# A change to a kernel

A Trainium2 kernel in Tile. Each change is traced through the code before it is run; then its result is given, and at the end why.

## The inputs

From the reference program:

~~~python
D_MODEL = 2048
BATCH = 1
SEQ = 256
DEPTH = 1
CHUNK = 64
D_MIX = D_MODEL
D_LRU = D_MIX // 2
D_POOL = D_MIX - D_LRU
LRU_HEADS = 16
LRU_HEAD_DIM = D_LRU // LRU_HEADS
CONV_WIDTH = 4
LRU_C = 8.0
POOL_WINDOWS = (2, 4, 8, 16)
POOL_GROUPS = len(POOL_WINDOWS)
POOL_GROUP_DIM = D_POOL // POOL_GROUPS
D_FF = ((8 * D_MODEL + 3 * 256 - 1) // (3 * 256)) * 256
N_MOD = 6
EPS = 1e-6
RET_HEADS = 4
RET_HEAD_DIM = 256
RET_WIDTH = RET_HEADS * RET_HEAD_DIM
RET_CHUNK = 128
RET_ROPE_THETA = 10000.0
MOBA_HEADS = 8
MOBA_HEAD_DIM = 128
MOBA_WIDTH = MOBA_HEADS * MOBA_HEAD_DIM
MOBA_BLOCK = 256
MOBA_TOPK = 3
MOBA_Q_CHUNK = 64
ROPE_THETA = 500000.0
ROT_DIM = MOBA_HEAD_DIM // 4
D_FF_2 = 5632
CONV_WIDTH_2 = 3
IN_SIZES = (RET_WIDTH, RET_WIDTH, RET_WIDTH, RET_WIDTH,
            MOBA_WIDTH, MOBA_WIDTH, MOBA_WIDTH,
            D_MODEL, D_MODEL)
IN_TOTAL = sum(IN_SIZES)
_drawn_inputs = setup_inputs
def setup_inputs(seed=0):
    out = dict(first_inputs(seed))
    for name, value in second_inputs(seed + 1).items():
        if name != "x":
            out[name + "_2"] = value
    return out
def setup_inputs(seed=0):
    import zlib
    import numpy as np
    out = dict(_drawn_inputs(seed))
    spreads = {}
    factors = {'g_norm_mix': 3.073,
     'b_conv': 3.804,
     'b_rg_a': 8.0,
     'b_rg_i': 8.0,
     'g_norm_ffn': 3.075,
     'ret_norm_w_2': 3.356,
     'conv_b_2': 8.0}
    for name, (base, spread) in spreads.items():
        noise = np.random.default_rng([zlib.crc32(name.encode()), seed]).standard_normal(out[name].shape)
        drawn = base * np.exp(spread * noise) if base else spread * noise
        out[name] = __import__('jax').numpy.asarray(drawn.astype(out[name].dtype))
    for name, factor in factors.items():
        out[name] = (out[name] * factor).astype(out[name].dtype)
    return out
~~~

## The kernel

This version passes the check below. Parts that the changes do not touch are left out, as marked.

~~~python
import math
from collections import deque
from contextlib import ExitStack
import numpy as np
import concourse.bass as bass
import concourse.tile as tile
from concourse import mybir
from concourse._compat import with_exitstack
P = 128
T = 256
D = 2048
KT = D // P
F = mybir.dt.float32
R = mybir.dt.float32r
AF = mybir.ActivationFunctionType
OP = mybir.AluOpType
EPS = 1e-6
NH = 44
# ... lines 19 to 25 stand in the diff
def _vec_layout():
    n = 0
    for name, cols in (("b_ada", 96), ("g_norm_mix", 16), ("g_norm_ffn", 16), ("g_norm_final", 16),
                       ("attn_norm_w_2", 16), ("ffn_norm_w_2", 16), ("final_norm_w_2", 16),
                       ("w_conv", 32), ("b_conv", 8), ("b_rg_a", 8), ("b_rg_i", 8),
                       ("lru_lambda", 8), ("ls_pool", 8), ("ret_norm_w_2", 8),
                       ("conv_w_2", 264), ("conv_b_2", 88)):
        VEC[name] = (n, cols)
        n += cols
    return n
# ... lines 36 to 47 stand in the diff
        ada.append(SH2 * 16 + k)
    def some_ada(n=1):
# ... lines 50 to 71 stand in the diff
    for part, (h0, h1) in enumerate(PARTS):
        for j in range(h0, h1):
            if j < PROG:
                continue
            w(("w", "gate1", j, col_chunk("w_ffn_gate", j)))
            some_ada()
# ... lines 78 to 84 stand in the diff
    for h in range(8):
        w(("w", "mq", h, col_chunk(W, 32 + h)))
    for h in range(8):
        w(("w", "mk", h, col_chunk(W, 40 + h)))
    for nb in range(2):
        for k0 in range(0, KT, 4):
# ... lines 91 to 100 left out
    for m in range(16 + AHEAD):
# ... lines 102 to 104 left out
        if m >= AHEAD:
            mm = m - AHEAD
            w(("w", "ups", mm, [("w_ret_up_2", k, mm) for k in range(8)] + [("w_moba_up_2", k, mm) for k in range(8)]))
    for m in range(16):
        w(("w", "out2", m, col_chunk("w_out_2", m)))
    for part, (h0, h1) in enumerate(PARTS):
# ... lines 111 to 117 stand in the diff
class Tiles:
    def __init__(self, kern, name, hl):
        self.kern, self.name, self.hl, self.units, self.done = kern, name, hl, {}, set()
        self.per = 2 if hl else 4
    def unit(self, i):
        if i not in self.units:
            shape, dt = ([P, 2, 2 * T], R) if self.hl else ([P, 4, T], F)
            self.units[i] = self.kern.unit(shape, dt, self.name)
        return self.units[i]
    def put(self, k, done=True):
        if done:
            self.done.add(k)
        return self.unit(k // self.per)[:, k % self.per]
    def __getitem__(self, k):
        while k not in self.done:
            self.kern.advance()
        return self.unit(k // self.per)[:, k % self.per]
    def pair(self, k, parts=P):
        self[k], self[k + 1]
        return self.unit(k // self.per)[:parts, k % self.per:k % self.per + 2]
class Kernel:
    def __init__(self, ctx, tc, ins, out):
        self.tc, self.nc, self.ins, self.out = tc, tc.nc, ins, out
        self.plan = make_plan()
        pool = lambda name, bufs, **k: ctx.enter_context(tc.tile_pool(name=name, bufs=bufs, **k))
# ... lines 143 to 152 stand in the diff
        ctx.enter_context(tc.manual_schedule())
        self.banks = [psum.tile([P, 512], F, name=f"bank{i}") for i in range(8)]
# ... lines 155 to 160 stand in the diff
    def tmp(self, n=T, name="tmp"):
        return (self.tmps if n <= T else self.tmps2).tile([P, n], F, tag="tmp", name=name)
    def hl(self, name):
        return Tiles(self, name, True)
    def f32(self, name):
        return Tiles(self, name, False)
# ... lines 167 to 175 stand in the diff
        return b
    def v(self, name, i=None, n=1):
        o, c = VEC[name]
        if i is None:
            return self.vec[:, o:o + c]
        return self.vec[:, o + i:o + i + n]
    def mm(self, out, lhsT, rhs, start, stop):
        self.nc.tensor.matmul(out, lhsT, rhs, start=start, stop=stop, skip_group_check=True)
    def later(self, n, *stages, when=None):
        def run():
            if when is not None and not when():
                self.push(1, run)
                return
            stages[0]()
            if len(stages) > 1:
                self.later(1, *stages[1:])
        self.push(n, run)
# ... lines 193 to 195 left out
    def advance(self):
        assert self.pending
        self.now += 1
        self.run_due()
    def run_due(self):
        while True:
            due = sorted((p for p in self.pending if p[0] <= self.now), key=lambda p: p[:2])
            if not due:
                return
            self.pending = [p for p in self.pending if p[0] > self.now]
            for p in due:
# ... lines 207 to 216 stand in the diff
            t = self.raws.tile([P, D], F, tag="raw", name="raw")
            nc.sync.dma_start(t, self.ins["ada"][self.ada_n])
            self.ada_n += 1
        elif it[0] == "keep":
            t = [self.unit([P, 8, P], name=it[1]) for _ in range(2)]
# ... lines 222 to 224 left out
        else:
            t = self.raws.tile([P, D], F, tag="raw", name="raw")
            nc.sync.dma_start(t, self.ins["ws"][self.w_n])
            self.w_n += 1
        self.loaded[n] = t
    def run(self):
# ... lines 231 to 238 stand in the diff
                raw = self.loaded.pop(n)
                for i in range(2):
# ... lines 241 to 276 stand in the diff
        self.pump()
        getattr(self, "s_" + it[1])(it[2], half, wh, wl, it[3])
    def prod2(self, bank, wh, wl, x, start, stop):
        self.mm(bank, wh, x, start, False)
        self.mm(bank[:, T:], wl, x[:, :T], False, stop)
    def prod3(self, acc, wh, wl, x, start, stop):
        self.mm(acc, wh, x[:, :T], start, False)
        self.mm(acc, wh, x[:, T:], False, False)
        self.mm(acc, wl, x[:, :T], False, stop)
    def col_group(self, X, half, wh, wl, tiles, three, *stages, when=None):
        if half == 0:
            self.cur = self.main_bank()
        b = self.cur
        for s in range(8):
            k = tiles[half * 8 + s][1]
            first, last = half == 0 and s == 0, half == 1 and s == 7
            if three:
                self.prod3(b[:, :T], wh[:, s], wl[:, s], X(k), first, last)
            else:
                self.prod2(b, wh[:, s], wl[:, s], X(k), first, last)
        if half == 1:
# ... lines 298 to 311 stand in the diff
            y = get(False)
            if scale is None:
                nc.scalar.copy(y[:, :T], src())
            else:
                nc.scalar.activation(y[:, :T], src(), AF.Copy, scale=scale)
        def lo():
            y = get(True)
            if scale is None:
                nc.vector.tensor_sub(y[:, T:], src(), y[:, :T].bitcast(F))
            else:
                nc.vector.scalar_tensor_tensor(y[:, T:], src(), scale, y[:, :T].bitcast(F), op0=OP.mult, op1=OP.subtract)
        return hi, lo
    def accumulate(self, acc, sq, first):
        if first:
            self.nc.gpsimd.tensor_copy(acc, sq)
        else:
            self.nc.gpsimd.tensor_add(acc, acc, sq)
    def new_acc(self):
        return self.accs.tile([P, T], F, tag="acc", name="acc")
# ... lines 331 to 335 left out
    def rsqrt_stages(self, src, scale, y, cols=2):
# ... lines 337 to 349 left out
    def spread_stages(self, cols, out):
        nc = self.nc
        st = {}
# ... lines 353 to 356 left out
        def product():
            st["b"] = self.side_bank()
            for j in range(2):
                self.mm(st["b"][:, j * P:(j + 1) * P], self.ones, st["d"][j], j == 0, True)
        def copy():
            nc.scalar.copy(out, st["b"][:, :T])
        return diag, product, copy
    def norm_factor(self, n, acc):
        self.rb_ready = False
        st = {}
        y = self.tin(2, "vy")
        def sums():
            st["s"] = self.token_sums(acc)
        def ready():
            self.rb_ready = True
        one, two = self.rsqrt_stages(lambda: st["s"], 1.0 / D, y)
        diag, product, copy = self.spread_stages(y, self.rb)
        self.later(n, sums, one, lambda: (two(), diag()), product, lambda: (copy(), ready()))
    def has_rb(self):
        return self.rb_ready
    def started(self):
        nc, ins, cs = self.nc, self.ins, self.consts
        self.vec = cs.tile([P, NVEC], F, name="vec")
# ... lines 380 to 387 stand in the diff
        for i in range(2):
# ... lines 389 to 395 stand in the diff
        for c in self.cact:
            nc.scalar.activation(c, c, AF.Silu)
        self.b1 = cs.tile([P, 32], F, name="b1")
        self.gs = cs.tile([P, 16], F, name="gs")
        self.sh = cs.tile([P, 16], F, name="sh")
        self.gt = cs.tile([P, 16], F, name="gt")
# ... lines 402 to 404 left out
        nc.vector.tensor_scalar(self.b1[:, :16], self.v("b_ada", SC1 * 16, 16), 1.0, None, op0=OP.add)
        nc.vector.tensor_scalar(self.b1[:, 16:], self.v("b_ada", SC2 * 16, 16), 1.0, None, op0=OP.add)
        self.X = self.hl("X")
        def squares(k0):
            for k in range(k0, k0 + 8):
                sq = self.tmp()
                nc.scalar.activation(sq, self.x[:, k], AF.Square)
                self.accumulate(self.acc, sq, k == 0)
        def consts():
# ... lines 414 to 416 left out
        self.acc = self.new_acc()
# ... lines 418 to 420 left out
    def log_sigmoid_stages(self):
# ... lines 422 to 438 left out
        def last():
# ... lines 440 to 445 left out
    def ada_done(self, i):
        nc = self.nc
        mod, k = divmod(i, 16)
        if mod in (SH1, SH2):
# ... lines 450 to 453 left out
            sc = SC1 if mod == SH1 else SC2
            o = 0 if mod == SH1 else 16
            g = self.v("g_norm_mix" if mod == SH1 else "g_norm_ffn", k)
            nc.vector.scalar_tensor_tensor(self.gs[:, k:k + 1], self.mod[:, sc * 16 + k:sc * 16 + k + 1],
                                           self.b1[:, o + k:o + k + 1], g, op0=OP.add, op1=OP.mult)
# ... lines 459 to 468 stand in the diff
        def one():
            t = self.tmp()
            nc.gpsimd.tensor_mul(t, self.x[:, k], self.rb)
            nc.scalar.activation(t, t, AF.Identity, scale=self.gs[:, k:k + 1], bias=self.sh[:, k:k + 1])
            y = X.put(k)
# ... lines 474 to 502 stand in the diff
        while d < w:
            o = bufs[i % 2]
            nc.gpsimd.tensor_add(o[:, :, d:], src[:, :, d:], src[:, :, :T - d])
            nc.gpsimd.tensor_copy(o[:, :, :d], src[:, :, :d])
            src = o
            d *= 2
# ... lines 509 to 538 stand in the diff
            self.mm(b[:, T:], self.w_gates[1][:, t], st["y"], False, True)
        def acts():
            b = st["g"]
            tr, ti, t2 = self.tmp(), self.tmp(), self.tmp()
            nc.scalar.activation(tr, b[:, :T], AF.Tanh, scale=0.5, bias=self.hb[:, t:t + 1])
            nc.scalar.activation(ti, b[:, T:], AF.Tanh, scale=0.5, bias=self.hb[:, 8 + t:9 + t])
            lp, ln = self.l4[:, t:t + 1], self.l4[:, 8 + t:9 + t]
            a = self.la.put(t)
            nc.scalar.activation(a, tr, AF.Exp, scale=lp, bias=lp)
            nc.scalar.activation(t2, tr, AF.Tanh, scale=ln, bias=ln)
# ... lines 549 to 598 stand in the diff
            if k == 0:
                while self.pending:
                    self.advance()
                self.X = self.hl("X")
                self.later(0, *self.modulated_stages(0))
# ... lines 604 to 609 left out
        if k == KT - 1 and half == 1:
            self.hid = self.hl("hid")
            hid = self.hid
            for j in range(PROG):
# ... lines 614 to 617 left out
                def mul(j=j, st=st):
                    nc.vector.tensor_mul(st["g"], self.banks[j][:, T:], st["g"])
                first = (lambda gate=gate, mul=mul: (gate(), mul()),) if j == 0 else (gate, mul)
# ... lines 621 to 623 left out
        hid = self.hid
        return self.split_stages(lambda d: hid.put(j % PARTS[1][0], d), src)
    def s_gate1(self, j, half, wh, wl, tiles):
        if half == 0 and j == PARTS[1][0]:
            self.hid = self.hl("hid")
        st = {}
        def add(b, t):
            self.nc.vector.tensor_add(t, b[:, :T], t)
            st["t"] = t
# ... lines 633 to 637 left out
    def s_up1(self, j, half, wh, wl, tiles):
        st = {}
        def add(b, t):
            self.nc.vector.tensor_add(t, b[:, :T], t)
            self.nc.vector.tensor_mul(t, t, self.sg.pop(j))
            st["t"] = t
        self.col_group(lambda k: self.X[k], half, wh, wl, tiles, False, add, *self.hid_stages(j, lambda: st["t"]),
                       when=lambda: j in self.sg)
    def down(self, half, wh, wl, tiles, part, evac):
        h0, h1 = PARTS[part]
# ... lines 648 to 657 stand in the diff
        def evac(m, b):
            x = self.x[:, m]
            g = self.gt[:, m:m + 1]
# ... lines 661 to 666 stand in the diff
            if m == 0:
                self.accA, self.accB = self.new_acc(), self.new_acc()
                self.X = self.hl("X")
            X = self.X
            hi, lo = self.split_stages(lambda d: X.put(m, d), lambda: x, self.gw[:, m:m + 1])
            def squares():
                hi()
                for acc, sc in ((self.accA, 1.0), (self.accB, self.v("g_norm_final", m))):
                    sq = self.tmp()
# ... lines 676 to 682 left out
    def load_consts2(self):
# ... lines 684 to 687 left out
        self.mask2 = self.consts.tile([P, T], F, name="mask2")
        nc.scalar.dma_start(self.mask2, self.ins["mask2"])
        self.decay = [self.decays[:, T * h:T * h + T] for h in range(4)]
        self.cosr, self.sinr = self.tabs[:, :T], self.tabs[:, T:2 * T]
        self.mcos, self.msin = self.tabs[:32, 2 * T:3 * T], self.tabs[:32, 3 * T:]
    def between(self, n):
        nc = self.nc
        self.rb_ready = False
        st = {}
# ... lines 697 to 715 left out
        def end():
            cc()
            ca()
            nc.vector.tensor_mul(self.cosr, self.cosr, self.rb)
            nc.vector.tensor_mul(self.sinr, self.sinr, self.rb)
            self.rb_ready = True
        def final(k):
# ... lines 723 to 729 stand in the diff
            setattr(self, name, self.f32(name))
        q = getattr(self, name)
        def evac(b, t):
            nc.vector.tensor_add(t, b[:, :T], t)
            nc.vector.tensor_mul(q.put(h), t, self.rb)
            if h % 2:
                self.later(1, *self.moba_rotary(q, h - 1))
        self.col_group(lambda k: self.X[k], half, wh, wl, tiles, False, evac, when=self.has_rb)
    def s_mq(self, *a):
        self.moba_qk("mq", *a)
    def s_mk(self, *a):
# ... lines 741 to 760 stand in the diff
        if half == 0 and k0 == 0:
            self.vb = [self.main_bank(), self.main_bank()]
            if nb == 0:
                setattr(self, name, [self.unit([P, 1024], name=name) for _ in range(2)])
        for kk in range(2):
# ... lines 766 to 768 left out
            for j in range(2):
                xh, xl = x[:, j * P:(j + 1) * P], x[:, T + j * P:T + (j + 1) * P]
                self.mm(self.vb[j], xh, w4h, k == 0, False)
                self.mm(self.vb[j], xh, w4l, False, False)
                self.mm(self.vb[j], xl, w4h, False, k == KT - 1)
        if half == 1 and k0 == KT - 4:
            t = getattr(self, name)
            vb = self.vb
# ... lines 777 to 782 stand in the diff
                if nb == 1 and name == "rv":
                    self.rv_ready = True
            self.later(1, evac)
# ... lines 786 to 790 left out
    def moba_head(self, h):
        nc = self.nc
        st = {}
        scale = 128.0 ** -0.5
        parts = ((0, P), (P, 3 * P))
        def scores():
# ... lines 797 to 800 left out
        def exps():
# ... lines 802 to 812 left out
        def normal():
            rs = self.tin(2, "rs")
            s = st["p"]
            nc.vector.reciprocal(rs, st["sm"])
# ... lines 817 to 827 stand in the diff
            self.mm(b[:, :T], v[0], st["pt"][:, :T], True, False)
            self.mm(b[:, P:T], v[1], st["pt"][:, T:3 * P], False, True)
# ... lines 830 to 836 stand in the diff
            setattr(self, name, self.f32(name))
        q = getattr(self, name)
        def evac(b, tt):
            nc.vector.tensor_add(q.put(t), b[:, :T], tt)
        def rotary():
            if t % 2:
# ... lines 843 to 848 left out
                def rest():
                    nc.vector.tensor_sub(x1, x1, s1)
                    nc.vector.tensor_add(x2, x2, s2)
# ... lines 852 to 861 left out
        st = {}
        def evac(b, tt):
            nc.vector.tensor_add(tt, b[:, :T], tt)
            nc.vector.tensor_mul(tt, tt, self.rb)
            st["t"] = tt
# ... lines 867 to 871 left out
    def ret_head(self, h):
        nc = self.nc
        st = {}
# ... lines 875 to 892 left out
        def squares():
            ss = self.tin(2, "ss")
            for i in range(2):
                sq = self.tmp()
# ... lines 897 to 900 left out
        def scaled():
# ... lines 902 to 906 left out
        def turn():
            b = st["t"] = self.side_bank()
            o = st["o"]
            for i in range(2):
                for d in range(2):
                    nc.tensor.transpose(b[:, d * T + i * P:d * T + (i + 1) * P],
                                        o[:, i * T + d * P:i * T + (d + 1) * P], self.ident)
        def gated():
            for d in range(2):
                i = 2 * h + d
                t = self.tmp()
# ... lines 918 to 924 stand in the diff
        g = getattr(self, name)
        st = {}
        def evac(b, t):
            self.nc.vector.tensor_add(t, b[:, :T], t)
            self.nc.vector.tensor_mul(t, t, self.rb)
            st["t"] = t
# ... lines 931 to 945 left out
        src = self.oret if half == 0 else self.omoba
        for s in range(8):
            self.prod2(b, wh[:, s], wl[:, s], src[s], s == 0, s == 7)
        st = {}
# ... lines 950 to 976 left out
        def add(b):
            nc.vector.tensor_add(x, b[:, :T], x)
            nc.vector.tensor_add(x, b[:, T:], x)
        def square():
            hi()
            sq = self.tmp()
            nc.scalar.activation(sq, x, AF.Square)
            self.accumulate(self.acc, sq, m == 0)
            if m == 15:
                self.norm_factor(1, self.acc)
# ... lines 987 to 1001 left out
        cw = lambda j: self.v("conv_w_2", j * 88 + i)
# ... lines 1003 to 1006 left out
    def s_a2(self, j, half, wh, wl, tiles):
        if half == 0 and j in (0, PARTS[1][0]):
            self.hid = self.hl("hid")
        st = {}
        def conv(b, t):
            st["y"] = self.conv2(b, t, j)
# ... lines 1013 to 1016 left out
    def s_b2(self, j, half, wh, wl, tiles):
        st = {}
        def conv(b, t):
            st["y"] = y = self.conv2(b, t, NH + j)
            self.nc.vector.tensor_mul(y, y, self.sg.pop(j))
        self.col_group(lambda k: self.X[k], half, wh, wl, tiles, False, conv, *self.hid_stages(j, lambda: st["y"]),
                       when=lambda: j in self.sg)
    def s_down2(self, info, half, wh, wl, tiles):
        nc = self.nc
        part = info[0]
        def evac(m, b):
            x = self.x[:, m]
# ... lines 1029 to 1040 stand in the diff
        self.down(half, wh, wl, tiles, part, evac)
    def finish(self):
        nc = self.nc
        for q in range(4):
# ... lines 1045 to 1052 stand in the diff
    Kernel(ctx, tc, ins, out).run()
def constants():
    i = np.arange(T, dtype=np.float64)
    c2 = np.zeros((P, 2048), np.float64)
    j = np.arange(P)[:, None]
# ... lines 1058 to 1066 left out
    ang = (pos[:, None] * f[None, :]).astype(np.float32).T.astype(np.float64)
    c2[0:16, 1536:1792] = c2[16:32, 1536:1792] = np.cos(ang)
    c2[0:16, 1792:], c2[16:32, 1792:] = -np.sin(ang), np.sin(ang)
    m = np.where(np.arange(P)[None, :] <= j, 0.0, -1e30)
    mask2 = np.concatenate([np.zeros((P, P)), m], 1)
# ... lines 1072 to 1082 stand in the diff
    plan = make_plan()
    src = {}
    for n in ("w_in", "w_out", "w_ffn_gate", "w_ffn_up", "w_ffn_down", "w_in_2", "w_ret_up_2", "w_moba_up_2",
              "w_out_2", "w_ffn_up_2", "w_ffn_down_2"):
        src[n] = a[n][0]
# ... lines 1088 to 1092 left out
        src[n] = bd.reshape(8 * P, P)
# ... lines 1094 to 1096 left out
    ada = np.empty((96, P, D), f32)
    iw = ia = 0
    for it in plan:
# ... lines 1100 to 1118 left out
    ins = {n: nc.dram_tensor(n, v.shape, mybir.dt.from_np(v.dtype), kind="ExternalInput").ap() for n, v in arrays.items()}
# ... lines 1120 to 1125 left out
~~~

## The check

Each version is built for the chip and then run in the instruction-level simulator with its race detector on. The run must end, and the outputs must be finite and agree with the reference within bounds. A version can fail by a data race, a semaphore race, a deadlock, NaN or inf, wrong values, a read of memory that it has not written, or a refusal by the build. The simulator fills memory that was never written with NaN and refuses most reads of bytes that still belong to an earlier tile. Tile gives a tile its slot at its first write; tiles of one tag take their slots in the order in which the code first writes them, while other ready work may be reordered; a deadlock over slots is found when the kernel is built. The race detector takes semaphore waits and drains, with what follows from them, as order. Queue order serves between TensorE's matmuls and transposes, except in the row-tile case below; on another engine it does not order a compute instruction's write after an earlier compute instruction's read, whatever the distance. It also counts as data races, when nothing orders them, two engines on one PSUM bank and 32-partition quadrant, reads included; two matmuls from different row tiles of one tiling mode into one bank and quadrant; and two Pool instructions in which different Q7 cores both read or both write the same 16 partitions, the cores being counted from each operand's start partition. A wait on an engine's compute instruction covers its earlier compute instructions. Most reads of SBUF or PSUM bytes last written under another tensor's name are refused, padding included.

## Change 1, to the kernel above

~~~diff
--- before.py
+++ after.py
@@ -19,7 +19,8 @@
 PARTS = ((0, 22), (22, 44))
 PROG = 8
 AHEAD = 3
-POOL_SHARE = {"xp": 3, "xr": 3, "gr": 3, "out1": 3, "prog": 3}
+POOL_ORDER = (3, 2, 1, 0)
+POOL_SHARE = {"mix": 3, "xp": 3, "out1": 3, "prog": 3}
 POOL_WINDOWS = (2, 4, 8, 16)
 SH1, SC1, GT1, SH2, SC2, GT2 = range(6)
 VEC = {}
@@ -36,12 +37,12 @@
 NVEC = _vec_layout()
 def col_chunk(w, m, kts=range(KT)):
     return [(w, k, m) for k in kts]
+def down_tiles(w, h0, h1):
+    first = [(w, k, m) for m in range(2) for k in range(h0, h1 - 2)] + [(w, k, m) for m in range(2) for k in (h1 - 2, h1 - 1)]
+    return first + [(w, k, m) for m in range(2, 16) for k in range(h0, h1)]
 def make_plan():
     plan = []
     w = plan.append
-    for k in range(KT):
-        w(("ada", SC1 * 16 + k))
-        w(("ada", SH1 * 16 + k))
     ada = deque([GT1 * 16 + k for k in range(16)])
     for k in range(KT):
         ada.append(SC2 * 16 + k)
@@ -50,22 +51,27 @@
         for _ in range(n):
             if ada:
                 w(("ada", ada.popleft()))
-    w(("keep", "pool", None, [("w_pool", 4 * g + 2 * c + d, 0) for g in range(4) for c in range(2) for d in range(2)]))
-    for m in range(16, 24):
-        w(("w", "xp", m - 16, col_chunk("w_in", m)))
-        some_ada()
-    w(("keep", "gates", None, [("w_rg_a", t, 0) for t in range(8)] + [("w_rg_i", t, 0) for t in range(8)]))
-    for m in range(0, 8):
-        w(("w", "xr", m, col_chunk("w_in", m)))
-        some_ada()
-    for m in range(8, 16):
-        w(("w", "gr", m - 8, col_chunk("w_in", m)))
-        some_ada()
+    for k in range(KT):
+        w(("ada", SC1 * 16 + k))
+        w(("ada", SH1 * 16 + k))
+        if k == KT - 1:
+            w(("keep", "gates", None, [("w_rg_a", t, 0) for t in range(8)] + [("w_rg_i", t, 0) for t in range(8)]))
+        w(("w", "mix", k, [("w_in", k, m) for m in range(16)]))
+    for i, g in enumerate(POOL_ORDER):
+        for c in range(2):
+            w(("w", "xp", 2 * g + c, col_chunk("w_in", 16 + 2 * g + c)))
+            some_ada()
+        if i == 0:
+            w(("keep", "pool", None, [("w_pool", 4 * g + 2 * c + d, 0) for g in range(4) for c in range(2) for d in range(2)]))
+    late = [8 + 2 * g + c for g in POOL_ORDER for c in range(2)]
     for m in range(16):
-        w(("w", "out1", m, col_chunk("w_out", m, list(range(8, 16)) + list(range(8)))))
+        if m < 2:
+            w(("w", "out1", m, [("w_out", k, j) for j in range(2) for k in (late if m else range(8))]))
+        else:
+            w(("w", "out1", m, col_chunk("w_out", m, list(range(8)) + late)))
         some_ada()
     for k in range(KT):
-        some_ada(2 if k >= KT - len(ada) // 2 else 0)
+        some_ada(len(ada) - 2 * (KT - 1 - k))
         w(("w", "prog", k, [("w_ffn_gate", k, j) for j in range(PROG)] + [("w_ffn_up", k, j) for j in range(PROG)]))
     assert not ada
     ada.extend(GT2 * 16 + k for k in range(16))
@@ -78,7 +84,7 @@
             w(("w", "up1", j, col_chunk("w_ffn_up", j)))
             if j < PROG + 4:
                 some_ada()
-        flat = [("w_ffn_down", k, m) for m in range(16) for k in range(h0, h1)]
+        flat = down_tiles("w_ffn_down", h0, h1)
         for c in range(0, len(flat), 16):
             w(("w", "down1", (part, c), flat[c:c + 16]))
     W = "w_in_2"
@@ -111,7 +117,7 @@
         for j in range(h0, h1):
             w(("w", "a2", j, col_chunk("w_ffn_up_2", j)))
             w(("w", "b2", j, col_chunk("w_ffn_up_2", NH + j)))
-        flat = [("w_ffn_down_2", k, m) for m in range(16) for k in range(h0, h1)]
+        flat = down_tiles("w_ffn_down_2", h0, h1)
         for c in range(0, len(flat), 16):
             w(("w", "down2", (part, c), flat[c:c + 16]))
     return plan
@@ -143,10 +149,10 @@
         self.consts = pool("consts", 1)
         self.raws = pool("raws", 4)
         self.whs = pool("whs", 5)
-        self.wls = pool("wls", 5)
+        self.wls = pool("wls", 4)
         self.unit_pool = pool("units", 24)
         self.tmps = pool("tmps", 8)
-        self.tmps2 = pool("tmps2", 2)
+        self.tmps2 = pool("tmps2", 4)
         self.tiny = pool("tiny", 12)
         self.accs = pool("accs", 2)
         psum = pool("psum", 1, space=bass.MemoryType.PSUM)
@@ -155,6 +161,7 @@
         self.main_i = self.side_i = 0
         self.pending = []
         self.side = deque()
+        self.busy = set()
         self.now = self.order = 0
     def unit(self, shape, dtype=F, name="unit"):
         return self.unit_pool.tile(shape, dtype, tag="unit", name=name)
@@ -167,9 +174,14 @@
     def tin(self, n, name="tin"):
         return self.tiny.tile([P, n], F, tag=f"tiny{n}", name=name)
     def main_bank(self):
-        b = self.banks[self.main_i % 5]
+        i = self.main_i % 5
+        while i in self.busy:
+            self.advance()
+        self.busy.add(i)
         self.main_i += 1
-        return b
+        return self.banks[i]
+    def free(self, *banks):
+        self.busy -= {i for i, b in enumerate(self.banks) if any(b is c for c in banks)}
     def side_bank(self):
         b = self.banks[5 + self.side_i % 3]
         self.side_i += 1
@@ -207,10 +219,19 @@
                 p[2]()
     def pump(self):
         if self.side:
-            self.side.popleft()()
+            for f in self.side.popleft():
+                f()
+    def add_side(self, fns, start=0):
+        for i, f in enumerate(fns):
+            while len(self.side) <= start + i:
+                self.side.append([])
+            self.side[start + i].append(f)
+    def fill(self):
+        while self.next_load < len(self.plan) and self.room:
+            self.load(self.next_load)
+            self.room -= self.plan[self.next_load][0] != "keep"
+            self.next_load += 1
     def load(self, n):
-        if n >= len(self.plan):
-            return
         it = self.plan[n]
         nc = self.nc
         if it[0] == "ada":
@@ -231,8 +252,8 @@
         self.loaded, self.ada_n, self.w_n = {}, 0, 0
         self.started()
         halves = deque()
-        for n in range(4):
-            self.load(n)
+        self.next_load, self.room = 0, 4
+        self.fill()
         self.start_work()
         for n, it in enumerate(self.plan):
             if it[0] == "ada":
@@ -241,36 +262,43 @@
                     h = raw[:, i * 1024:(i + 1) * 1024]
                     self.nc.vector.scalar_tensor_tensor(h, h, 1.0, self.cact[i], op0=OP.mult, op1=OP.mult,
                                                         accum_out=self.mod2[:, i, it[1]:it[1] + 1])
-                self.load(n + 4)
+                self.room += 1
+                self.fill()
                 self.ada_done(it[1])
                 if not halves:
                     self.now += 1
                     self.run_due()
             elif it[0] == "keep":
-                self.load(n + 4)
                 setattr(self, "w_" + it[1], self.loaded.pop(n))
             else:
                 raw = self.loaded.pop(n)
                 for half in range(2):
                     wh = self.whs.tile([P, 8, P], R, tag="wh", name="wh")
-                    wl = self.wls.tile([P, 8, P], R, tag="wl", name="wl")
                     src = raw[:, half * 1024:(half + 1) * 1024]
-                    whf, wlf = (a.rearrange("p a b -> p (a b)") for a in (wh, wl))
-                    self.nc.scalar.copy(whf, src)
-                    self.n_half += 1
-                    pool = it[1] in POOL_SHARE and self.n_half % POOL_SHARE[it[1]] == 0
-                    (self.nc.gpsimd if pool else self.nc.vector).tensor_sub(wlf, src, whf.bitcast(F))
-                    if half == 1:
-                        self.load(n + 4)
-                    halves.append((it, half, wh, wl))
+                    self.nc.scalar.copy(wh.rearrange("p a b -> p (a b)"), src)
+                    halves.append([it, half, wh, src])
+                    if len(halves) > 1:
+                        self.low(halves[-2])
                     if len(halves) > 3:
                         self.consume(*halves.popleft())
+        self.low(halves[-1])
         while halves:
             self.consume(*halves.popleft())
         while self.pending:
             self.advance()
         self.finish()
     n_half = 0
+    def low(self, h):
+        it, half, wh, src = h
+        wl = self.wls.tile([P, 8, P], R, tag="wl", name="wl")
+        self.n_half += 1
+        pool = it[1] in POOL_SHARE and self.n_half % POOL_SHARE[it[1]] == 0
+        (self.nc.gpsimd if pool else self.nc.vector).tensor_sub(wl.rearrange("p a b -> p (a b)"), src,
+                                                                wh.rearrange("p a b -> p (a b)").bitcast(F))
+        if half == 1:
+            self.room += 1
+            self.fill()
+        h[:] = [it, half, wh, wl]
     def consume(self, it, half, wh, wl):
         self.now += 1
         self.run_due()
@@ -298,14 +326,14 @@
             self.evac(b, three, *stages, when=when)
     def evac(self, b, three, *stages, when=None):
         if three:
-            self.later(1, lambda: stages[0](b), *stages[1:], when=when)
+            self.later(1, lambda: (stages[0](b), self.free(b)), *stages[1:], when=when)
         else:
             box = []
             def copy():
                 box.append(self.tmp())
                 self.nc.scalar.copy(box[0], b[:, T:])
             self.later(1, copy)
-            self.later(2, lambda: stages[0](b, box[0]), *stages[1:], when=when)
+            self.later(2, lambda: (stages[0](b, box[0]), self.free(b)), *stages[1:], when=when)
     def split_stages(self, get, src, scale=None):
         nc = self.nc
         def hi():
@@ -380,8 +408,7 @@
         self.mod2 = cs.tile([P, 2, 96], F, name="mod2")
         self.mod = cs.tile([P, 96], F, name="mod")
         self.ones = cs.tile([P, P], F, name="ones")
-        self.idents = cs.tile([P, P + 32], F, name="ident")
-        self.ident, self.ident_swap = self.idents[:, :P], self.idents[:, P:]
+        self.ident = cs.tile([P, P], F, name="ident")
         self.rb = cs.tile([P, T], F, name="rb")
         self.x = cs.tile([P, KT, T], F, name="x")
         self.cact = [self.unit([P, 1024], name="cact") for _ in range(2)]
@@ -389,7 +416,7 @@
             nc.scalar.dma_start(self.cact[i], ins["c"][:, i * 1024:(i + 1) * 1024].to_broadcast([P, 1024]))
         nc.scalar.dma_start(self.vec, ins["vec"])
         nc.scalar.dma_start(self.x, ins["x"])
-        nc.scalar.dma_start(self.idents, ins["ident"])
+        nc.scalar.dma_start(self.ident, ins["ident"])
         nc.gpsimd.memset(self.ones, 1.0)
     def start_work(self):
         nc, cs = self.nc, self.consts
@@ -459,10 +486,9 @@
             nc.vector.tensor_add(self.sh[:, k:k + 1], self.mod[:, i:i + 1], self.v("b_ada", i))
             if mod == SH1:
                 self.later(1, *self.modulated_stages(k), when=self.has_rb)
-        elif k == 15 and mod in (GT1, GT2):
-            c = slice(mod * 16, mod * 16 + 16)
-            nc.vector.tensor_add(self.gt, self.mod2[:, 0, c], self.mod2[:, 1, c])
-            nc.vector.tensor_add(self.gt, self.gt, self.v("b_ada", mod * 16, 16))
+        else:
+            nc.vector.tensor_add(self.gt[:, k:k + 1], self.mod2[:, 0, i:i + 1], self.mod2[:, 1, i:i + 1])
+            nc.vector.tensor_add(self.gt[:, k:k + 1], self.gt[:, k:k + 1], self.v("b_ada", i))
     def modulated_stages(self, k):
         nc = self.nc
         X = self.X
@@ -474,29 +500,52 @@
             nc.scalar.copy(y[:, :T], t)
             nc.gpsimd.tensor_sub(y[:, T:], t, y[:, :T].bitcast(F))
         return (one,)
+    def s_mix(self, k, half, wh, wl, tiles):
+        nc = self.nc
+        for s in range(8):
+            self.prod3(self.banks[s][:, half * T:(half + 1) * T], wh[:, s], wl[:, s], self.X[k],
+                       k == 0 and half == 0, k == KT - 1)
+        if k == KT - 1 and half == 1:
+            self.main_i = 0
+            self.xr, self.gel = self.f32("xr"), self.f32("gel")
+            self.ly, self.la, self.lz = (self.f32(n) for n in ("ly", "la", "lz"))
+            self.ylru, self.ypool = self.hl("ylru"), self.hl("ypool")
+            def out():
+                for t in range(8):
+                    nc.vector.tensor_copy(self.xr.put(t), self.banks[t][:, :T])
+                    nc.scalar.activation(self.gel.put(t), self.banks[t][:, T:], AF.Gelu_apprx_tanh)
+            self.later(1, out)
+            for t in range(8):
+                self.later(2 + t, *self.lru_stages(t))
     def s_xp(self, m, half, wh, wl, tiles):
+        g, c = divmod(m, 2)
+        if c == 0 and half == 0:
+            self.win = [None, None]
         def evac(b):
-            g, c = divmod(m, 2)
-            if m == 0:
-                self.win = [self.unit([P, 2, T], name="win") for _ in range(3)]
-                self.cnt = self.consts.tile([P, 4, 2, 16], F, name="cnt")
-                self.nc.scalar.dma_start(self.cnt, self.ins["cnt"])
-                self.ypool = self.hl("ypool")
+            if c == 0:
+                self.win[0] = self.unit([P, 2, T], name="xp")
+                self.win[1] = self.unit([P, 2, 2, T], name="win")
+                if g == POOL_ORDER[0]:
+                    self.cnt = self.consts.tile([P, 4, 2, 16], F, name="cnt")
+                    self.nc.scalar.dma_start(self.cnt, self.ins["cnt"])
             self.nc.scalar.copy(self.win[0][:, c], b[:, :T])
             if c == 1:
                 st = {}
+                win = list(self.win)
                 def windows():
-                    st["p"] = self.windows(g)
+                    st["p"] = self.windows(g, win)
                 def product():
                     st["b"] = self.pool_out(g, st["p"])
-                outs = [self.split_stages(lambda d, i=i: self.ypool.put(i, d), lambda i=i: st["b"][i % 2][:, :T],
+                outs = [self.split_stages(lambda d, i=i: self.ypool.put(i, d), lambda i=i: st["b"][:, i % 2 * T:(i % 2 + 1) * T],
                                           self.v("ls_pool", i)) for i in (2 * g, 2 * g + 1)]
-                self.later(1, windows, product, lambda: [o[0]() for o in outs], lambda: [o[1]() for o in outs])
+                self.later(0, windows)
+                self.later(2, product, lambda: [o[0]() for o in outs],
+                           lambda: ([o[1]() for o in outs], self.free(st["b"])))
         self.col_group(lambda k: self.X[k], half, wh, wl, tiles, True, evac)
-    def windows(self, g):
-        nc = self.nc
-        src = self.win[0]
-        bufs = self.win[1:]
+    def windows(self, g, win):
+        nc = self.nc
+        src = win[0]
+        bufs = [win[1][:, 0], win[1][:, 1]]
         d = 1
         i = 0
         w = POOL_WINDOWS[g]
@@ -509,30 +558,25 @@
             i += 1
         nc.gpsimd.tensor_mul(src[:, :, :16], src[:, :, :16], self.cnt[:, g])
         o = bufs[i % 2]
-        nc.vector.scalar_tensor_tensor(o, src, 1.0 / w, self.win[0], op0=OP.mult, op1=OP.subtract)
+        nc.vector.scalar_tensor_tensor(o, src, 1.0 / w, win[0], op0=OP.mult, op1=OP.subtract)
         return o
     def pool_out(self, g, pooled):
-        bs = []
+        b = self.main_bank()
         for d in range(2):
-            b = self.side_bank()
             for c in range(2):
-                self.mm(b[:, :T], self.w_pool[g // 2][:, 4 * (g % 2) + 2 * c + d], pooled[:, c], c == 0, c == 1)
-            bs.append(b)
-        return bs
-    def s_xr(self, t, half, wh, wl, tiles):
-        nc = self.nc
-        def evac(b):
-            if t == 0:
-                self.ly, self.la, self.lz, self.lu, self.lh = (self.f32(n) for n in ("ly", "la", "lz", "lu", "lh"))
-            y = self.ly.put(t)
+                self.mm(b[:, d * T:(d + 1) * T], self.w_pool[g // 2][:, 4 * (g % 2) + 2 * c + d], pooled[:, c],
+                        d == 0 and c == 0, c == 1)
+        return b
+    def lru_stages(self, t):
+        nc = self.nc
+        st = {}
+        def conv():
+            y, x = self.ly.put(t), self.xr[t]
             cw = lambda j: self.v("w_conv", j * 8 + t)
-            nc.scalar.activation(y, b[:, :T], AF.Identity, scale=cw(3), bias=self.v("b_conv", t))
-            st["b"], st["y"] = b, y
-        def conv():
-            b, y = st["b"], st["y"]
+            nc.vector.tensor_scalar(y, x, cw(3), self.v("b_conv", t), op0=OP.mult, op1=OP.add)
             for j, s in ((2, 1), (1, 2), (0, 3)):
-                nc.vector.scalar_tensor_tensor(y[:, s:], b[:, :T - s], self.v("w_conv", j * 8 + t), y[:, s:],
-                                               op0=OP.mult, op1=OP.add)
+                nc.vector.scalar_tensor_tensor(y[:, s:], x[:, :T - s], cw(j), y[:, s:], op0=OP.mult, op1=OP.add)
+            st["y"] = y
         def product():
             b = st["g"] = self.side_bank()
             self.mm(b[:, :T], self.w_gates[0][:, t], st["y"], True, True)
@@ -549,50 +593,51 @@
             nc.scalar.activation(self.lz.put(t), a, AF.Square)
             st["ti"], st["t2"] = ti, t2
         def rest():
-            z = self.lz[t]
+            z, y = self.lz[t], st["y"]
             nc.vector.scalar_tensor_tensor(z, z, 1.0, st["t2"], op0=OP.add, op1=OP.mult)
-            nc.vector.scalar_tensor_tensor(self.lu.put(t), st["ti"], 1.0, st["y"], op0=OP.add, op1=OP.mult)
+            nc.vector.scalar_tensor_tensor(y, st["ti"], 1.0, y, op0=OP.add, op1=OP.mult)
             if t == 7:
-                self.later(1, self.lru_sqrt)
-        st = {}
-        self.col_group(lambda k: self.X[k], half, wh, wl, tiles, True, evac, conv, product, acts, rest)
-    def lru_sqrt(self):
-        nc = self.nc
-        for q in range(2):
-            z = self.lz.unit(q)
-            nc.scalar.activation(z, z, AF.Sqrt, scale=0.25)
+                self.later(1, *self.lru_end())
+        return conv, product, acts, rest
+    def lru_end(self):
+        nc = self.nc
+        def sqrt():
+            for q in range(2):
+                z = self.lz.unit(q)
+                nc.scalar.activation(z, z, AF.Sqrt, scale=0.25)
         def scan(t):
-            u = self.lu[t]
-            nc.vector.tensor_mul(u, u, self.lz[t])
-            nc.vector.tensor_tensor_scan(self.lh.put(t), self.la[t], u, 0.0, op0=OP.mult, op1=OP.add)
-        self.side.extend((lambda t=t: scan(t)) for t in range(8))
-    def s_gr(self, t, half, wh, wl, tiles):
-        nc = self.nc
-        def evac(b):
-            if t == 0:
-                self.gel = self.f32("gel")
-                self.ylru = self.hl("ylru")
-                self.acc = self.new_acc()
-            nc.scalar.activation(self.gel.put(t), b[:, :T], AF.Gelu_apprx_tanh)
-            if t >= 4:
-                for i in (2 * t - 8, 2 * t - 7):
-                    def mul(i=i):
-                        g = self.gel[i]
-                        nc.vector.tensor_mul(g, g, self.lh[i])
-                    self.later(1, mul, *self.split_stages(lambda d, i=i: self.ylru.put(i, d), lambda i=i: self.gel[i]))
-        self.col_group(lambda k: self.X[k], half, wh, wl, tiles, True, evac)
+            u, z, g = self.ly[t], self.lz[t], self.gel[t]
+            nc.vector.tensor_mul(u, u, z)
+            nc.vector.tensor_tensor_scan(z, self.la[t], u, 0.0, op0=OP.mult, op1=OP.add)
+            nc.vector.tensor_mul(g, g, z)
+            self.later(1, *self.split_stages(lambda d: self.ylru.put(t, d), lambda: g))
+        return (sqrt,) + tuple(lambda q=q: (scan(2 * q), scan(2 * q + 1)) for q in range(4))
     def s_out1(self, m, half, wh, wl, tiles):
         nc = self.nc
-        x = self.x[:, m]
-        def evac(b):
-            nc.vector.scalar_tensor_tensor(x, b[:, :T], self.gt[:, m:m + 1], x, op0=OP.mult, op1=OP.add)
-        def square():
-            sq = self.tmp()
-            nc.scalar.activation(sq, x, AF.Square)
-            self.accumulate(self.acc, sq, m == 0)
-            if m == 15:
-                self.norm_factor(1, self.acc)
-        self.col_group(lambda k: (self.ypool if k >= 8 else self.ylru)[k % 8], half, wh, wl, tiles, True, evac, square)
+        if m == 0 and half == 0:
+            self.acc = self.new_acc()
+        def evac(m, b):
+            x = self.x[:, m]
+            def add():
+                nc.vector.scalar_tensor_tensor(x, b[:, :T], self.gt[:, m:m + 1], x, op0=OP.mult, op1=OP.add)
+                self.free(b)
+            def square():
+                sq = self.tmp()
+                nc.scalar.activation(sq, x, AF.Square)
+                self.accumulate(self.acc, sq, m == 0)
+                if m == 15:
+                    self.norm_factor(1, self.acc)
+            self.later(1, add, square)
+        first, last = 0, 8 + 2 * POOL_ORDER[-1] + 1
+        for s in range(8):
+            _, k, j = tiles[half * 8 + s]
+            if k == first:
+                self.ob[j] = self.main_bank()
+            y = (self.ypool if k >= 8 else self.ylru)[k % 8]
+            self.prod3(self.ob[j][:, :T], wh[:, s], wl[:, s], y, k == first, k == last)
+            if k == last:
+                evac(j, self.ob.pop(j))
+    ob = {}
     def s_prog(self, k, half, wh, wl, tiles):
         nc = self.nc
         if half == 0:
@@ -648,10 +693,10 @@
         for s in range(8):
             _, k, m = tiles[half * 8 + s]
             if k == h0:
-                self.cur = self.main_bank()
-            self.prod2(self.cur, wh[:, s], wl[:, s], self.hid[k - h0], k == h0, k == h1 - 1)
+                self.ob[m] = self.main_bank()
+            self.prod2(self.ob[m], wh[:, s], wl[:, s], self.hid[k - h0], k == h0, k == h1 - 1)
             if k == h1 - 1:
-                evac(m, self.cur)
+                evac(m, self.ob.pop(m))
     def s_down1(self, info, half, wh, wl, tiles):
         nc = self.nc
         part = info[0]
@@ -661,6 +706,7 @@
             def add():
                 nc.vector.scalar_tensor_tensor(x, b[:, :T], g, x, op0=OP.mult, op1=OP.add)
                 nc.vector.scalar_tensor_tensor(x, b[:, T:], g, x, op0=OP.mult, op1=OP.add)
+                self.free(b)
             if part == 0:
                 self.later(1, add)
                 return
@@ -723,7 +769,7 @@
             x = self.x[:, k]
             nc.vector.scalar_tensor_tensor(x, x, self.v("g_norm_final", k), self.ra, op0=OP.mult, op1=OP.mult)
         self.later(n, sums, a1, mid, both, lambda: (pc(), pa()), end,
-                   lambda: self.side.extend((lambda k=k: final(k)) for k in range(KT)))
+                   lambda: self.add_side([lambda k=k: final(k) for k in range(KT)]))
     def moba_qk(self, name, h, half, wh, wl, tiles):
         nc = self.nc
         if h == 0 and half == 0:
@@ -741,20 +787,16 @@
         self.moba_qk("mk", *a)
     def moba_rotary(self, q, h):
         nc = self.nc
-        st = {}
-        def product():
-            st["b"] = self.side_bank()
-            self.mm(st["b"][:32], self.ident_swap, q.pair(h), True, True)
-        def rest():
+        def turn():
             s = self.tmp(2 * T, name="sw")
             sv = s[:32].rearrange("p (a b) -> p a b", a=2)
-            bv = st["b"][:32].rearrange("p (a b) -> p a b", a=2)
             qv = q.pair(h, 32)
             cb = lambda a: a[:, None, :].to_broadcast([32, 2, T])
-            nc.vector.tensor_mul(sv, bv, cb(self.msin))
+            nc.vector.stream_shuffle(sv, qv, [(i + 16) % 32 for i in range(32)])
+            nc.vector.tensor_mul(sv, sv, cb(self.msin))
             nc.vector.tensor_mul(qv, qv, cb(self.mcos))
             nc.vector.tensor_add(qv, qv, sv)
-        return product, rest
+        return (turn,)
     def tok_major(self, name, info, half, wh, wl, tiles):
         nc = self.nc
         nb, k0 = info
@@ -777,6 +819,7 @@
             def evac():
                 for j in range(2):
                     nc.scalar.activation(t[j][:, 512 * nb:512 * nb + 512], vb[j], AF.Copy, scale=self.rc[:, j:j + 1])
+                self.free(*vb)
                 if nb == 1 and name == "mv":
                     for h in range(8):
                         self.moba_head(h)
@@ -817,11 +860,12 @@
             for i, (c0, c1) in enumerate(parts):
                 nc.vector.tensor_scalar(s[:, c0:c1], s[:, c0:c1], rs[:, i:i + 1], None, op0=OP.mult)
         def turn():
-            b = self.side_bank()
+            b = st["t"] = self.side_bank()
             for i in range(3):
                 nc.tensor.transpose(b[:, i * P:(i + 1) * P], st["p"][:, i * P:(i + 1) * P], self.ident)
+        def copy():
             st["pt"] = self.tmp(2 * T, name="pt")
-            nc.scalar.copy(st["pt"][:, :3 * P], b[:, :3 * P])
+            nc.scalar.copy(st["pt"][:, :3 * P], st["t"][:, :3 * P])
         def values():
             b = st["o"] = self.side_bank()
             v = [a[:, h * P:(h + 1) * P] for a in self.mv]
@@ -830,7 +874,7 @@
             if h == 0:
                 self.omoba = self.hl("omoba")
             self.later(1, *self.split_stages(lambda d: self.omoba.put(h, d), lambda: st["o"][:, :T]))
-        self.side.extend((scores, exps, lambda: (normal(), turn()), values))
+        self.add_side((scores, exps, normal, turn, copy, values), 3 * h)
     def ret_qk(self, name, t, half, wh, wl, tiles):
         nc = self.nc
         if t == 0 and half == 0:
@@ -918,7 +962,7 @@
                 nc.vector.scalar_tensor_tensor(t, st["t"][:, d * T:(d + 1) * T], self.v("ret_norm_w_2", i), self.rg[i],
                                                op0=OP.mult, op1=OP.mult)
                 self.later(1, *self.split_stages(lambda d, i=i: self.oret.put(i, d), lambda t=t: t))
-        self.side.extend((scores, decay, values, squares, scaled, turn, gated))
+        self.add_side((scores, decay, values, squares, scaled, turn, gated))
     def gate2(self, name, m, half, wh, wl, tiles):
         if m == 0 and half == 0:
             setattr(self, name, self.f32(name))
@@ -1029,12 +1073,14 @@
             def add():
                 nc.vector.tensor_add(x, b[:, :T], x)
                 nc.vector.tensor_add(x, b[:, T:], x)
+                self.free(b)
             def square():
                 if m == 0:
                     self.acc = self.new_acc()
                 sq = self.tmp()
                 nc.scalar.activation(sq, x, AF.Square)
                 self.accumulate(self.acc, sq, m == 0)
+                nc.scalar.activation(x, x, AF.Copy, scale=self.v("final_norm_w_2", m))
                 if m == 15:
                     self.norm_factor(1, self.acc)
             self.later(1, add, *((square,) if part else ()))
@@ -1045,8 +1091,7 @@
             o = self.unit([P, 4, T], name="o")
             for k in range(4):
                 m = 4 * q + k
-                nc.vector.scalar_tensor_tensor(o[:, k], self.x[:, m], self.v("final_norm_w_2", m), self.rb,
-                                               op0=OP.mult, op1=OP.mult)
+                (nc.gpsimd if k == 3 else nc.vector).tensor_mul(o[:, k], self.x[:, m], self.rb)
             nc.sync.dma_start(self.out[:, 4 * q:4 * q + 4], o)
 @with_exitstack
 def build(ctx: ExitStack, tc, ins, out):
@@ -1072,11 +1117,8 @@
     cnt = np.ones((P, 4, 2, 16))
     for g, w in enumerate(POOL_WINDOWS):
         cnt[:, g] = w / np.minimum(np.arange(1, 17), w)
-    swap = np.zeros((P, 32))
-    for p in range(32):
-        swap[(p + 16) % 32, p] = 1.0
     f32 = lambda a: np.ascontiguousarray(a, dtype=np.float32)
-    return {"c2": f32(c2), "mask2": f32(mask2), "cnt": f32(cnt), "ident": f32(np.concatenate([np.eye(P), swap], 1))}
+    return {"c2": f32(c2), "mask2": f32(mask2), "cnt": f32(cnt), "ident": f32(np.eye(P))}
 def lay_out(inputs):
     a = {k: np.asarray(v) for k, v in inputs.items()}
     f32 = np.float32
~~~

### Trace

1. The hunks, in order.
- Constants and plan: `POOL_ORDER`, `POOL_SHARE`; `mix` items replace `xr`/`gr`; `xp` order 3,2,1,0; `out1` 0 and 1 interleaved; `down_tiles`; ada placement.
- Pools: `wls` 5 to 4, `tmps2` 2 to 4.
- `busy`, `main_bank`, `free`, `add_side`, `fill`, `low`: bank reservation, side slots, raw loading.
- `idents` becomes `ident`; `gt` is written by column in an `else`.
- `s_mix` on all 8 banks; `xp` windows as one unit; `pool_out` on one main bank.
- LRU as stages that reuse `ly`, `lz`, `gel`.
- `out1`, `down`: banks held in `ob`.
- `moba_rotary` by `stream_shuffle`; moba and retention heads in side slots.
- Final weight folded into `x`; one `finish` multiply in four on Pool; `swap` removed.

2. Raw loading. `room` starts at 4; each raw load takes one and each `low` of half 1, or each ada product, returns one. Is a `keep` always loaded before its pop? At a keep, only the preceding w item can still hold a raw, so `fill` has passed it; keeps cost no room. On adding half i, `low` treats i-1 and `consume` takes i-3. Three `wl` tiles are live against 4 slots, and four `wh` against 5. The last half gets `self.low(halves[-1])`. This closes.

3. `s_mix` accumulation. k=0, half 0: bank s, columns 0:256, start on the first matmul. k=0, half 1: columns 256:512, no start. By the Trainium skill's PSUM page, `first_mm` clears the whole bank's bits, so half 1 overwrites at k=0 and adds afterwards. k=15 has no start. Banks 5 to 7 are also side banks: does `norm_factor` still use one? `self.X[k]` is evaluated before the matmul and waits for a modulated stage gated by `has_rb`; that flag follows the last norm copy. The norm's use is over.

4. `out` against the next users. Let N be the tick of mix 15, half 1. `out` runs at N+1 in `run_due`, before `s_xp` takes bank 0. The VectorE copy and the ScalarE Gelu share each bank, but touch tiles Tile tracks, so same-bank accesses are serialised. The first LRU side bank is taken at N+3.

5. Unit slots (24). `keep pool` is loaded just before N: `cact` 2, `X` 8, gates 2, pool 2 make 14. `xr` and `gel` make 18. Convolutions run at N+2+t, acts at N+4+t. At N+8 the demand is `cact` 2, `X` 8, gates 2, pool 2, `xr` 1, `gel` 2, `ly` 2, `la` 2, `lz` 2, the second group's `xp` 1, `ypool` 1: 25. Is this a cycle? The 25th waits for conv(7) at N+9, a VectorE read of `xr` writing the already placed `ly` unit. VectorE work before it is rest(3) and `low(11)`, whose `wh` ScalarE copied earlier. So it runs while ScalarE waits, and frees `xr`.

6. The next one: `win[1]` at N+9 waits for the gates, read last by product(7) at N+10 on TensorE. That needs conv(7), a side bank read by acts(4), and halves whose low parts were emitted earlier; Pool's wait is not on that path. Gates then free two slots. At N+15 the scans of t=2 and 3 release `ly`, `la` and `lz` unit 0 and `X` ends at N+16, so later demand stays resolvable. It is a stall, not a cycle. For `tmps`, two steps' `ti`, `t2` plus one `tr` make 5 of 8.

7. Pool branch. g=3: evac m=6 at N+3, m=7 at N+5, windows also N+5, product N+7. `self.win = [None, None]` is set by m=4, half 0 at N+5 after `run_due`, and `win = list(self.win)` has captured the pair. Window 16 takes four doublings, ending in buffer 1, output in buffer 0; window 2 ends in 0, output in 1. In `pool_out`, start holds only for d=0, c=0; d=1 finds clear bits. `free` follows the low parts at N+9.

8. LRU values. `y` gets the factor and bias, then taps with shifts 1, 2, 3 from `x`, a separate tile. `u` replaces `y` after the gate product read it. The scan overwrites `z` after `u *= z`. Order is by dependence, so this closes.

9. `out1`. First chunk: k=0..7 for j=0 and 1; second: `late` = 14,15,12,13,10,11,8,9 for both. `first` is 0 and `last` is 9, so each bank starts and ends once. `gt` column k: the `else` also catches SC1 and SC2. SC1 writes precede GT1; SC2 columns 0 to 3 come with `out1` 8 to 14, after those columns served; columns 4 to 15 come during prog, after its k=0 drained pending. GT2 then rewrites all 16. Ada count: 48-24 = 24 remain; k=4 takes 2 and k=15 ends at zero, so each SH2 column precedes its prog.

10. Bank rotation after prog. Before, 8+8+8+16 = 40 groups left `main_i % 5` = 0. Now `main_i` is reset at mix, then 8+4+16 = 28 gives 3. Prog banks are not in `busy`, and `first` treats j=0 specially, as if bank 0 were reused first. If gate1 took bank 3 before `mul(3)` reads `self.banks[3][:, T:]`, values would be wrong. Lines 604 to 609 and 621 to 623 are left out: neither the stage delays nor a possible `main_i = 0` in `s_prog` can be seen. The printed lines do not establish a fault; the risk stays open.

11. `busy` elsewhere. `evac`, `down` adds, `out1` and `tok_major` all free. The ups item's bank acquisition and end are left out; `evac` exists apart from `col_group`, which frees if used there. No printed leak.

12. Side slots. Moba head h starts at 3h: scores 3h, turn 3h+3, values 3h+5. Bank order is turn(h-1), scores(h), values(h-1), each reused three calls later, after its reader. Retention heads start at slot 0; their call site is left out. At four halves apart, a values bank is read to slot 4 and reused at 6.

13. Rotary: shuffle by (i+16)%32 is what `swap` computed, on 32 partitions from 0, SBUF fp32. The DVE reshape block permutes 32 ways. `sv` is written first, then both multiplies and the add.

14. `down_tiles`: 352 tiles, 22 chunks; m=0 and 1 each start at h0 and end at h1-1. `x` scaling follows `Square`, and the norm uses unscaled squares. The Pool multiply in `finish` is SBUF only. Space: `wls` gives back 4 KiB, `tmps2` takes 4 KiB, `ident` shrinks by 128 bytes.

15. Weighing: no printed line fails. The riskiest new accesses are the 25th unit, closed by conv(7) being free to run on VectorE, and gate1's first bank after prog, which rests on unseen lines. A pass is forecast, with wrong values as the main alternative and a slot deadlock next.

Verdict before the run: it passes the check (chance of passing: 64 in 100).

### Result

The version passed the check.

## Why change 1 passed

A near version read memory that it had not written, or went out of bounds:

~~~text
RuntimeError: Attempt to read data for sbuf tensor gt_123 (id: 22) accessed memory that's uninitialized
~~~

From that version to this one:

~~~diff
--- before.py
+++ after.py
@@ -487,8 +487,7 @@
             if mod == SH1:
                 self.later(1, *self.modulated_stages(k), when=self.has_rb)
-        elif k == 15 and mod in (GT1, GT2):
-            c = slice(mod * 16, mod * 16 + 16)
-            nc.vector.tensor_add(self.gt, self.mod2[:, 0, c], self.mod2[:, 1, c])
-            nc.vector.tensor_add(self.gt, self.gt, self.v("b_ada", mod * 16, 16))
+        else:
+            nc.vector.tensor_add(self.gt[:, k:k + 1], self.mod2[:, 0, i:i + 1], self.mod2[:, 1, i:i + 1])
+            nc.vector.tensor_add(self.gt[:, k:k + 1], self.gt[:, k:k + 1], self.v("b_ada", i))
     def modulated_stages(self, k):
         nc = self.nc
@@ -538,8 +537,9 @@
                 def product():
                     st["b"] = self.pool_out(g, st["p"])
-                outs = [self.split_stages(lambda d, i=i: self.ypool.put(i, d), lambda i=i: st["b"][i % 2][:, :T],
+                outs = [self.split_stages(lambda d, i=i: self.ypool.put(i, d), lambda i=i: st["b"][:, i % 2 * T:(i % 2 + 1) * T],
                                           self.v("ls_pool", i)) for i in (2 * g, 2 * g + 1)]
                 self.later(0, windows)
-                self.later(2, product, lambda: [o[0]() for o in outs], lambda: [o[1]() for o in outs])
+                self.later(2, product, lambda: [o[0]() for o in outs],
+                           lambda: ([o[1]() for o in outs], self.free(st["b"])))
         self.col_group(lambda k: self.X[k], half, wh, wl, tiles, True, evac)
     def windows(self, g, win):
@@ -562,11 +562,10 @@
         return o
     def pool_out(self, g, pooled):
-        bs = []
+        b = self.main_bank()
         for d in range(2):
-            b = self.side_bank()
             for c in range(2):
-                self.mm(b[:, :T], self.w_pool[g // 2][:, 4 * (g % 2) + 2 * c + d], pooled[:, c], c == 0, c == 1)
-            bs.append(b)
-        return bs
+                self.mm(b[:, d * T:(d + 1) * T], self.w_pool[g // 2][:, 4 * (g % 2) + 2 * c + d], pooled[:, c],
+                        d == 0 and c == 0, c == 1)
+        return b
     def lru_stages(self, t):
         nc = self.nc
~~~

The weak place is the gate column that `out1` reads: `x, b[:, :T], self.gt[:, m:m + 1]`. The old plan called `some_ada()` 24 times before `out1`, so the GT1 item with k = 15 was done and all of `gt` was written. The new plan calls it only 8 times there, once per `xp` item. GT1 columns 8 to 15 follow `out1` items 0 to 7.

With `elif k == 15 and mod in (GT1, GT2)` the first write to `gt` is emitted after `out1` 7. The `add` for m = 0 is emitted while the halves of `out1` 3 are being appended, so it reads NaN-filled bytes, as the message on `gt_123` says.

The passing `else` writes one column per item. Columns 0 to 7 are ready before `out1`, and column m from 8 up is written after `out1` m - 8. That branch also fires for SC1 and SC2. SC1 writes precede GT1. SC2 columns 0 to 3 come after `out1` 8, 10, 12 and 14, and columns 4 to 15 come during `prog`, after the drain. GT2 then rewrites all 16.

The deciding rule is the checker's: a VectorE read of SBUF bytes never written is refused. The order comes from the printed plan.

On a chip. No chip run of this version is shown, and a pass in the simulator leaves that open.

The trace in hindsight. The forecast was right. Step 9 decided it in part: it counts the ada items and shows that SC1 and SC2 writes into `gt` do no harm. It never states that GT1 column m is written before `out1` m reads it, and step 15 names the 25th unit and gate1's first bank as the risks instead. The recount agrees: 25 units at N+8, 28 groups giving 3, 24 ada items left, 352 tiles in 22 chunks. The pass settles the slot doubt of step 5 and the bank doubt of step 10. Steps 10, 11 and 12 rested partly on left-out lines; step 12 assumed the spacing of the retention heads.

To carry over. When a plan moves producer items later among their consumers, count for each column which item writes it and which item first reads it. A write kept until the last item of a group may then come after the first read.
